# A change to a kernel

A Trainium2 kernel in raw Bass. Each change is traced through the code before it is run; then its result is given, and at the end why.

## The inputs

From the reference program:

~~~python
D_MODEL = 1024
BATCH = 1
SEQ = 256
DEPTH = 1
DEC_BATCH = 8
DEC_SEQ = 8
PAST_LEN = 1024
PAGE_SIZE = 128
HEAD_DIM = 64
N_HEADS = D_MODEL // HEAD_DIM
A_HEADS = N_HEADS // 2
B_HEADS = N_HEADS - A_HEADS
B_KV_HEADS = 2
B_GROUP = B_HEADS // B_KV_HEADS
A_PATTERNS = ((128, 1), (512, 4), (2048, 16))
A_BUF_MAX = 2048
CMP_LEN = 32
CMP_STRIDE = 16
CMP_HID = 256
SEL_BLOCK = 64
SEL_TOPN = 16
WIN = 512
BAND_BLOCK = 128
SEL_QBLOCK = 16
ROPE_THETA = 500000.0
ROT_DIM = HEAD_DIM // 4
ATTN_SCALE = HEAD_DIM ** -0.5
PEER_HEADS = 8
PEER_KEYS = 128
PEER_EXPERTS = PEER_KEYS * PEER_KEYS
PEER_DK = 256
PEER_TOPK = 16
PEER_CHUNK = 256
LN_EPS = 1e-5
DN_ALPHA = (2 * DEPTH) ** 0.25
DN_BETA = (8 * DEPTH) ** -0.25
PROJ_SIZES = (A_HEADS * HEAD_DIM,) * 3 + (B_HEADS * HEAD_DIM,) + (B_KV_HEADS * HEAD_DIM,) * 6 + (3 * B_HEADS,)
PROJ_DIM = sum(PROJ_SIZES)
kernel_name = 'hymba_longnet_nsa_peer'
~~~

The reference program's inputs, by name, type and shape:

~~~text
x_prompt: float32 [1, 256, 1024]
x_sample: float32 [8, 8, 1024]
cache_a_k: float32 [1, 8, 1024, 8, 64]
cache_a_v: float32 [1, 8, 1024, 8, 64]
cache_cmp_k: float32 [1, 80, 128, 2, 64]
cache_cmp_v: float32 [1, 80, 128, 2, 64]
cache_sel_k: float32 [1, 80, 128, 2, 64]
cache_sel_v: float32 [1, 80, 128, 2, 64]
cache_win_k: float32 [1, 8, 512, 2, 64]
cache_win_v: float32 [1, 8, 512, 2, 64]
page_table: int32 [8, 8]
w_in: float32 [1, 1024, 2840]
w_o: float32 [1, 1024, 1024]
cmp_pe_k: float32 [1, 32, 64]
cmp_w1_k: float32 [1, 2048, 256]
cmp_w2_k: float32 [1, 256, 64]
cmp_pe_v: float32 [1, 32, 64]
cmp_w1_v: float32 [1, 2048, 256]
cmp_w2_v: float32 [1, 256, 64]
ln1_g: float32 [1, 1024]
ln1_b: float32 [1, 1024]
ln2_g: float32 [1, 1024]
ln2_b: float32 [1, 1024]
peer_wq: float32 [1, 1024, 2048]
peer_k1: float32 [1, 8, 128, 128]
peer_k2: float32 [1, 8, 128, 128]
peer_u: float32 [1, 16384, 1024]
peer_v: float32 [1, 16384, 1024]
~~~

## The kernel

This version passes the check below. Parts that the changes do not touch are left out, as marked.

~~~python
from contextlib import ExitStack
import numpy as np
import concourse.bass as bass
from concourse import mybir
F32 = mybir.dt.float32
F32R = mybir.dt.float32r
BF16 = mybir.dt.bfloat16
I32 = mybir.dt.int32
U32 = mybir.dt.uint32
ALU = mybir.AluOpType
ACT = mybir.ActivationFunctionType
AX = mybir.AxisListType
class Names:
    pass
P = 128
D = 1024
KD = D // P
SEQ = 256
NB = 8
NT = 8
ROWS = SEQ + NB * NT
TILES = 3
RT = [P, P, NB * NT]
PAST = 1024
# ... lines 25 to 30 left out
ROT = HD // 4
HALF = ROT // 2
# ... lines 33 to 54 left out
def project_block(nc, d, t, s):
    with ExitStack() as ctx:
        sb = lambda n, sh, dt=F32: ctx.enter_context(nc.sbuf_tensor(n, sh, dt))
        xT = t.big[:, 0:KD * ROWS].rearrange("p (k n) -> p k n", k=KD)
# ... lines 59 to 155 left out
        def _(act):
            def evac(n):
                if n:
                    act.wait_ge(s["evac"], 3 * n)
                for i in range(TILES):
# ... lines 161 to 168 left out
                    src = ps[3 * (n % 2) + i]
# ... lines 170 to 193 left out
        def _(ve):
            cos = lambda i: c0[:, P + HALF * i:P + HALF * (i + 1)]
            sin = lambda i: c0[:, P + HALF * (TILES + i):P + HALF * (TILES + i + 1)]
            def split(u):
                n, x = steps[u]
                c = 2 * WCOLS[n]
                ve.wait_ge(s["w_hi"], u + 1)
                if n == 0:
                    k = slice(2 * x, 2 * x + 2)
                    ve.tensor_tensor(xh[:, k, ROWS:HWC], xT[:, k, SEQ:ROWS], xh[:, k, SEQ:ROWS].bitcast(F32), ALU.subtract)
                    ve.tensor_tensor(xl[:, k], xT[:, k, 0:SEQ], xh[:, k, 0:SEQ].bitcast(F32), ALU.subtract)
                if u >= 2:
                    ve.wait_ge(s["w_used"], u - 1)
                ve.tensor_tensor(wl[:, u % 2, 0:c], w[u % 3][:, 0:c], wh[:, u % 2, 0:c].bitcast(F32), ALU.subtract).then_inc(s["w_lo"], 1)
# ... lines 208 to 218 left out
            def turn_rope(i):
# ... lines 220 to 224 left out
                x1, x2 = z[:, :, 0:HALF], z[:, :, HALF:ROT]
# ... lines 226 to 270 left out
def keep_copy(gp, d, s, c):
    b, x = c // 10, c % 10
    r = slice(32 * (x % 4), 32 * (x % 4 + 1))
    if x < 4:
        dst, src = d.keep_ak[b, r], d.a_k[b, r, :, NT:PAST]
    elif x < 8:
        r = slice(r.start, min(r.stop, P - 1))
        dst, src = d.keep_av[b, r], d.a_v[b, r.start + 1:r.stop + 1]
    elif x == 8:
        dst, src = d.keep_wk[b], d.w_k[b, :, NT:512]
    else:
        dst, src = d.keep_wv[b], d.w_v[b, 2:P]
    gp.dma_start(dst, src).then_inc(s["kept"], 16)
def load_cmp_pages(eng, t, d, s, slot, first, places=range(PAGES)):
# ... lines 285 to 288 left out
def compress_block(nc, d, t, s):
    with ExitStack() as ctx:
        sb = lambda n, sh, dt=F32: ctx.enter_context(nc.sbuf_tensor(n, sh, dt))
# ... lines 292 to 311 left out
        def _(pe):
            pe.wait_ge(s["w1"], 64)
            def hidden(u):
                b, a = units[u]
                pe.wait_ge(s[f"cmp_pg{b % 2}"], 16 * PAGES * (b // 2 + 1))
                if u >= 2:
                    pe.wait_ge(s["cmp_gelu"], 2 * (u - 1))
                pages_n = PAGES if b else PAGES + 3
                n = 8 * pages_n
                for h in range(2):
                    for c in range(CMP_W1):
                        rhs = pages[:, b % 2, 0:pages_n, a, :, c % 8, :].rearrange("p g k b -> p k g b")
                        o = ph[u % 2][:, h, :, 1:1 + n] if c < 8 else ph[u % 2][:, h, :, 0:n]
                        mm = pe.matmul(o.rearrange("p k (g b) -> p k g b", b=8), w1[a][:, c, h * P:(h + 1) * P], rhs,
                                       start=(c == 0), stop=(c == CMP_W1 - 1), skip_group_check=True)
                mm.then_inc(s["cmp_hid"], 1)
# ... lines 328 to 398 left out
NSEL = 17
def attention_block(nc, d, t, s, front):
    with ExitStack() as ctx:
        sb = lambda n, sh, dt=F32: ctx.enter_context(nc.sbuf_tensor(n, sh, dt))
# ... lines 403 to 429 left out
        x1 = wk[0:64, 512:512 + NB * NSEL]
# ... lines 431 to 438 left out
        bank = lambda i: t.psum[:, i]
        KINDS = ["A", "cmp", "sel", "win"]
        units = [(i, c, k) for i in range(2) for c in range(4) for k in KINDS]
        NU = len(units)
# ... lines 443 to 638 left out
        def _(act):
# ... lines 640 to 646 left out
            def p_out(u):
# ... lines 648 to 651 left out
                src = bank(4 + u % 2)[0:kr, :].rearrange("p (e x q) -> p e x q", e=2, x=2)[:, :, 0:nk, :]
# ... lines 653 to 717 left out
        def _(ve):
# ... lines 719 to 795 left out
            ve.tensor_copy(x1[:], bank(2)[0:64, 0:NB * NSEL]).then_inc(s["i_pc"], 1)
            ve.wait_ge(s["i_mm"], 4)
            ve.tensor_scalar(imp[:], bank(7)[0:64, 0:NB * NSEL].rearrange("p (b j) -> p b j", j=NSEL)[:, :, 14:0:-1], -1.0, None, ALU.mult).then_inc(s["i_sel"], 1)
# ... lines 799 to 807 left out
            ve.tensor_tensor(pen[:, :, 1:15], ca[0:64, CA_RV:CA_RV + 14].unsqueeze(1).broadcast_to([64, NB, 14]),
                             tif[:].unsqueeze(2).broadcast_to([64, NB, 14]), ALU.is_equal).then_inc(s["i_sel"], 1)
            ve.wait_ge(s["i_sel"], 3 + 2 * NB)
            ve.tensor_scalar(pen[:, :, 1:15], pen[:, :, 1:15], NEG, None, ALU.mult).then_inc(s["i_pen"], 1)
# ... lines 812 to 816 left out
            def negmax(b, n):
# ... lines 818 to 820 left out
                ve.tensor_reduce(z, v, AX.X, ALU.max, negate=True).then_inc(s["s_max"], 1)
            def normed(b):
# ... lines 823 to 827 left out
                ve.tensor_tensor(stB[:, b, :, 3], stB[:, b, :, 2], gs[:, b, 1:3], ALU.mult).then_inc(s["s_fac"], 1)
# ... lines 829 to 833 left out
                ve.tensor_scalar(z, o[0:64, P:2 * P], gs[:, b, 0:1], None, ALU.mult).then_inc(s["s_branch"], 1)
                ve.tensor_scalar(oA[:, q, :], o[:, 0:P], stA[:, b, 2:3], None, ALU.mult)
                ve.wait_ge(s["s_branch"], 2 * b + 1)
                ve.scalar_tensor_tensor(z, o[0:64, 2 * P:3 * P], stB[:, b, 0, 3:4], z, ALU.mult, ALU.add).then_inc(s["s_branch"], 1)
                ve.wait_ge(s["s_branch"], 2 * b + 2)
                ve.scalar_tensor_tensor(z, o[0:64, 3 * P:4 * P], stB[:, b, 1, 3:4], z, ALU.mult, ALU.add).then_inc(s["s_normed"], 1)
# ... lines 840 to 867 left out
TOPK = 16
PAIRS = [TOPK // (a + 1) for a in range(8)]
POFF = [sum(PAIRS[:a]) for a in range(9)]
NPAIR = POFF[8] + 8
HU = 2 * NH + NH // 2
LOW = -3e38
class Norm:
    def __init__(self, s, first, x, psum, y, lnp, bn, mv):
        self.s, self.first, self.x, self.psum, self.y, self.lnp, self.bn, self.mv = s, first, x, psum, y, lnp, bn, mv
    def moments(self, ve, i):
        s, T, r = self.s, self.first + i, RT[i]
        x, y, bn, mv = self.x(i), self.y(i), self.bn, self.mv
        for h in range(2):
            c = slice(512 * h, 512 * (h + 1))
            ve.scalar_tensor_tensor(y[:, c], x[:, c], ALPHA, self.psum(i, h), ALU.mult, ALU.add).then_inc(s["ln_sum"], 1)
# ... lines 883 to 890 left out
        ve.tensor_scalar(mv[0:r, i, 2:3], mv[0:r, i, 1:2], EPS, None, ALU.add).then_inc(s["ln_var"], 1)
# ... lines 892 to 895 left out
    def factors(self, ve, i):
# ... lines 897 to 900 left out
        ve.scalar_tensor_tensor(mv[:, 3:4], mv[:, 0:1], -1.0, mv[:, 2:3], ALU.mult, ALU.mult).then_inc(s["ln_fac"], 1)
# ... lines 902 to 905 left out
    def gain(self, eng, i, h):
        s, T, r, c = self.s, self.first + i, RT[i], slice(512 * h, 512 * (h + 1))
        mid, end = [("ln_lg", "ln_l"), ("ln_rg", "ln_r")][h]
        y = self.y(i)[:, c]
        eng.wait_ge(s["ln_scaled"], T + 1)
        if T and h:
            eng.wait_ge(s[end], T)
# ... lines 913 to 918 stand in the diff
        wo = t.big[:].rearrange("p (k n) -> p k n", k=KD)
        xr = sb("x_rows", [P, TILES, D])
        ln = sb("ln1", [P, 2, D])
# ... lines 922 to 928 stand in the diff
        ix = sb("top_idx", [P, 2, 4, TOPK], U32)
        ixf = sb("top_idxf", [P, 2, 4, TOPK])
        i128 = sb("top_idx128", [P, 2, 2, TOPK])
        cv = sb("pair_vals", [P, 2, NPAIR])
        cv2 = sb("pair_vals2", [P, 2, NPAIR])
        ci = sb("pair_ids", [P, 2, 2, NPAIR])
# ... lines 935 to 941 stand in the diff
        den = sb("gate_sum", [P, 2, HU])
        cT = sb("ids_turned", [P, ROWS])
        gT = sb("gates_turned", [P, ROWS])
# ... lines 945 to 949 left out
        OT, x1, ident = t.OT, t.x1, t.c0[:, 0:P]
        bank = lambda i: t.psum[:, i]
        norm = Norm(s, 0, lambda i: xr[0:RT[i], i, :], lambda i, h: bank(2 * i + h)[0:RT[i], :], lambda i: x1[0:RT[i], i, :], ln, bn, mv)
# ... lines 953 to 958 stand in the diff
                sp.dma_start(xr[0:RT[i], i, :], d.x_rows[P * i:P * i + RT[i], :]).then_inc(s["ld_xr"], 16)
# ... lines 960 to 962 left out
            sp.dma_start(ky[:], d.peer_keys).then_inc(s["ld_ky"], 16)
# ... lines 964 to 981 stand in the diff
                    for k in range(KD):
# ... lines 983 to 986 left out
                mm.then_inc(s["o_mm"], 1)
# ... lines 988 to 998 left out
            for g in range(4):
# ... lines 1000 to 1007 left out
                for i, l in by_group[g]:
# ... lines 1009 to 1011 left out
                    for j in range(4):
                        for r0, q in ([(0, 4 * l + j)] if i < 2 else [(0, 4 * l + j), (64, 4 * l + 8 + j)]):
# ... lines 1014 to 1019 stand in the diff
                h = slice(8 * i, min(8 * i + 8, HU))
                n = 16 * (h.stop - h.start)
                pe.transpose(bank(4 + i)[0:n, 0:P], ids[:, h].rearrange("p h k -> p (h k)"), ident)
                pe.transpose(bank(4 + i)[0:n, P:2 * P], bv[:, h].rearrange("p h k -> p (h k)"), ident).then_inc(s["id_turn"], 1)
        @block.scalar
        def _(act):
# ... lines 1026 to 1028 left out
            for x in range(2 * TILES):
                i, c = x // 2, 4 * (x % 2)
                act.wait_ge(s["x_turn"], x + 1)
                act.activation(xT[:, c:c + 4, P * i:P * i + RT[i]], bank(6 + x % 2).rearrange("p (c q) -> p c q", q=P)[:, :, 0:RT[i]],
                               ACT.Copy).then_inc(s["x_out"], 1)
            act.wait_ge(s["x_out"], 6)
            for g in range(4):
                for j in range(4 * g, 4 * g + 4):
                    act.wait_ge(s["q_mm"], j + 1)
                    act.activation(qT[:, j, :], bank(j % 2)[:, 0:ROWS], ACT.Copy).then_inc(s["q_out"], 1)
                for x in by_group[g]:
                    u = units.index(x)
                    act.wait_ge(s["sc_mm"], u + 1)
# ... lines 1042 to 1049 stand in the diff
        def _(gp):
            gp.wait_ge(s["ld_xr"], 80)
            for i in range(TILES):
                norm.gain(gp, i, 1)
            gp.wait_ge(s["ln_r"], TILES)
            for u in range(len(units)):
# ... lines 1056 to 1067 left out
                if u >= 2:
                    gp.wait_ge(s["id_mul"], u - 1)
                gp.tensor_scalar(i128[:, q], z[:, :, 0, :], float(P), None, ALU.mult).then_inc(s["pr128"], 1)
# ... lines 1071 to 1074 left out
                gp.tensor_tensor(ci[:, q, :, POFF[8]:NPAIR], i128[:, q, :, 8:16], z[:, :, 1, 0].unsqueeze(2).broadcast_to([P, 2, 8]), ALU.add)\
                  .then_inc(s["pair"], 1)
                gp.wait_ge(s["pair"], u + 1)
# ... lines 1078 to 1084 stand in the diff
        @block.vector
        def _(ve):
            ve.wait_ge(s["ld_ky"], 32)
            ve.tensor_copy(iop[:], io[:].unsqueeze(2).broadcast_to([P, NPAIR, TOPK])).then_inc(s["g_den"], 1)
            ve.wait_ge(s["g_den"], 1)
            ve.wait_ge(s["ld_xr"], 80)
            for i in range(TILES):
                r = RT[i]
                ve.wait_ge(s["o_mm"], i + 1)
# ... lines 1094 to 1096 left out
            def top16(n, base, src, src2, vals, idxs, names):
                a, b, c = names
                for j in range(n):
                    ve.max(vals(j)[:, 0:8], src(j)).then_inc(s[a], 1)
                ve.wait_ge(s[a], base + n)
                for j in range(n):
                    ve.max_index(idxs(j)[:, 0:8], vals(j)[:, 0:8], src(j))
                    ve.match_replace(src2(j), vals(j)[:, 0:8], src(j), LOW).then_inc(s[b], 1)
# ... lines 1105 to 1107 left out
                ve.wait_ge(s[a + "b"], base + n)
                for j in range(n):
# ... lines 1110 to 1116 stand in the diff
                if u >= 2:
                    ve.wait_ge(s["pair_v"], u - 1)
# ... lines 1119 to 1132 left out
                if u >= 2:
                    ve.wait_ge(s["id_mul"], u - 1)
                ve.tensor_tensor(eq[:, q], iop[:].unsqueeze(1).broadcast_to([P, 2, NPAIR, TOPK]),
                                 bf[:].unsqueeze(2).broadcast_to([P, 2, NPAIR, TOPK]), ALU.is_equal).then_inc(s["id_eq"], 1)
# ... lines 1137 to 1141 left out
            ve.tensor_reduce(den[:, 0], bv[:], AX.X, ALU.add).then_inc(s["g_den"], 1)
# ... lines 1143 to 1145 left out
            ve.tensor_tensor(bv[:], bv[:], over(den[:, 0]), ALU.mult).then_inc(s["g_fin"], 1)
# ... lines 1147 to 1159 left out
            def after(ins):
                step[0] += 1
                ins.then_inc(s["split"], 1)
                ve.wait_ge(s["split"], step[0])
# ... lines 1164 to 1175 left out
NE = 128
GT = 8
GRP = 64
HWC = TILES * P
assert ROWS + RT[2] == HWC
# ... lines 1181 to 1186 stand in the diff
        sb = lambda n, sh, dt=F32: ctx.enter_context(nc.sbuf_tensor(n, sh, dt))
        W = sb("gate_matrix", [P, 2, NE, GRP])
        Wt = sb("gate_tile", [P, 2, P])
        us = t.big[:, 0:2 * D].rearrange("p (s n) -> p s n", s=2)
# ... lines 1191 to 1205 stand in the diff
        Z = sb("sample_weights", [P, 2, 2, 32])
        bn = sb("ln2_bn", [P, 12])
        mv = sb("ln2_mv", [P, TILES, 4])
        block = ctx.enter_context(nc.Block())
        bank = lambda i: t.psum[:, i]
        slot = lambda q: t.psum[:, 2 * q:2 * q + 2].rearrange("p b n -> p (b n)")
        YS, ST, H = bank(4), bank(5), bank(6)
        x1 = lambda i: t.x1[0:RT[i], i, :]
        ident = t.c0[:, 0:P]
        ysl = gr[0:64, 0, 0:512]
        sums = lambda i, h: bank(2 * i + h) if i < 2 else (YS[0:64, :], ysl)[h]
# ... lines 1217 to 1252 stand in the diff
                    sp.wait_ge(s[done], TILES + i + 1)
                    sp.dma_start(d.o_y[P * i:P * i + RT[i], c], x1(i)[:, c]).then_inc(s["st_y"], 16)
            sp.wait_ge(s["st_y"], 96)
        @block.tensor
        def _(pe):
            pe.sem_inc(s["c_mm"], 2)
            pe.sem_inc(s["y_mm"], 1)
            def product1(n, q):
                pe.wait_ge(s["u_lo"], n + 1)
                pe.wait_ge(s["gelu"], n)
                for k in range(KD):
                    kc = slice(k * P, (k + 1) * P)
                    pe.matmul(H[:, 0:SEQ], uh[:, q, kc], x1h[:, k, :], start=(k == 0), stop=False)
# ... lines 1266 to 1274 stand in the diff
                        for h in range(2):
                            mm = pe.matmul(bank(2 * i + h), a[:, q, r], b[:, q, 512 * h:512 * (h + 1)], start=False,
                                           stop=stop and x == 2, skip_group_check=True)
                    if stop:
                        mm.then_inc(s["y_done"], 1)
                if not stop:
                    mm.then_inc(s["y_mm"], 1)
            def gate_rows(c, q):
                out = slot(q)
                pe.wait_ge(s["onehot"], c + 1)
                pe.wait_ge(s["W_out"], c + 1)
                for r in range(GT):
                    mm = pe.matmul(out[:, r * NE:(r + 1) * NE], A[:, q, r, :], E[:, q, r, :], start=True, stop=True)
                mm.then_inc(s["c_mm"], 1)
            def sample_values(b):
                pe.wait_ge(s["v_gates"], b + 1)
                for x in range(UN):
                    pe.wait_ge(s[f"ld_g{x}"], b * 16 + 16 * 17)
                for e in range(2):
                    for g in range(2):
                        for h in range(2):
                            o = 64 * h + 32 * g
                            mm = pe.matmul(YS[o:o + 32, :], Z[:, e, g, :], gr[:, 2 * e + g, 512 * h:512 * (h + 1)], start=False, stop=False,
# ... lines 1298 to 1307 stand in the diff
                        pe.matmul(H[:, 0:SEQ], uh[:, 0, kc], x1h[:, k, :], start=(k == 0), stop=False)
                        pe.matmul(H[:, 0:SEQ], uh[:, 0, kc], x1l[:, k, :], start=False, stop=False)
# ... lines 1310 to 1395 stand in the diff
            def onehots(c, q):
                ve.wait_ge(s["c_mm"], c + 1)
                ve.tensor_tensor(E[:, q], iof.unsqueeze(1).broadcast_to([P, GT, NE]),
                                 t.i2[:, bass.ds(c * GT, GT)].unsqueeze(2).broadcast_to([P, GT, NE]), ALU.is_equal)
                for r in range(GT):
                    one = bass.ds(c * GT + r, 1)
                    ins = ve.tensor_scalar(A[:, q, r], iof, t.i1[:, one], t.gt[:, one], ALU.is_equal, ALU.mult)
                ins.then_inc(s["onehot"], 1)
# ... lines 1404 to 1438 stand in the diff
                    ve.tensor_tensor(hs[:], hs[:], t.sg[:], ALU.mult).then_inc(s["n_gate"], 1)
# ... lines 1440 to 1450 stand in the diff
            for i in range(2):
                ve.wait_ge(s["y_done"], i + 1)
# ... lines 1453 to 1462 left out
        def _(gp):
            def gather_u(m):
                gp.indirect_dma_start(gr[:, m % UN, :], None, d.peer_u_rows, bass.IndirectOffsetOnAxis(t.uix[:, m:m + 1], 0))\
                  .then_inc(s[f"ld_g{m % UN}"], 16)
            def gather_v(b, x):
                r = 32 * (x % 2) + 2 * b + x // 2
                gp.indirect_dma_start(gr[:, x, :], None, d.peer_v.rearrange("a p n -> (a p) n"), bass.IndirectOffsetOnAxis(t.vix[:, r:r + 1], 0))\
                  .then_inc(s[f"ld_g{x}"], 16)
# ... lines 1471 to 1476 stand in the diff
            for b in range(16):
                for x in range(UN):
                    if b:
                        gp.wait_ge(s["v_mm"], b)
                    else:
                        gp.wait_ge(s["dots"], 60 + x + 1)
                    gather_v(b, x)
                if b:
                    for e in range(2):
                        ins = gp.memset(Z[:, e, :, 2 * b - 2 + e], 0.0)
                    ins.then_inc(s["v_clear"], 1)
                else:
                    gp.wait_ge(s["n_turned"], 2)
                gp.wait_ge(s["v_clear"], b + 1)
                for e in range(2):
                    ins = gp.tensor_copy(Z[:, e, :, 2 * b + e], sT[:, 2 * b + e:NS:32])
                ins.then_inc(s["v_gates"], 1)
# ... lines 1494 to 1528 left out
def layouts(x):
# ... lines 1530 to 1536 left out
    qa, ka, va, qb, kc, vc, ks, vs, kw, vw, gl = [w[:, cut[i]:cut[i + 1]] for i in range(11)]
# ... lines 1538 to 1573 left out
s_sel_used s_branch s_normed s_out_turned s_OT i_pc i_mm i_dve i_sel i_pen ld_wo0 ld_wo1 ld_xr ld_ky ld_wq0 ld_wq1 ld_wq2
ld_wq3 o_mm x_turn x_out x_hi x_lo q_mm q_out sc_mm sc_out ln_sum ln_st ln_mean ln_var ln_root ln_fac ln_scaled ln_lg
# ... lines 1576 to 1582 stand in the diff
        s = {n: ctx.enter_context(nc.semaphore(n)) for n in SEMS}
        t = Names()
        t.psum = ctx.enter_context(nc.psum_tensor("psum", [P, 8, 512], F32))
        t.c0 = sb("c0", [P, C0_W])
        t.OT = sb("OT", [P, KD, ROWS])
        t.big = sb("big", [P, KD * D])
# ... lines 1589 to 1598 left out
        with ExitStack() as c1:
            front = {n: c1.enter_context(nc.semaphore(n)) for n in FRONT_SEMS}
# ... lines 1601 to 1609 left out
        attention_block(nc, d, t, s, front)
# ... lines 1611 to 1616 stand in the diff
        t.gt = sb("gates_of", [P, SEQ])
# ... lines 1618 to 1622 left out
def kernel(**inputs):
# ... lines 1624 to 1628 left out
    for n, v in arrays.items():
        d.__dict__[n] = nc.dram_tensor("in_" + n, v.shape, mybir.dt.from_np(v.dtype), kind="ExternalInput").ap()
    for n, shape in OUTS.items():
# ... lines 1632 to 1637 stand in the diff
    new = lambda a: a[SEQ:].reshape(1, NB, NT, -1, HD)
    old = lambda a: a[:SEQ].reshape(1, 1, SEQ, -1, HD)
    kc, vc, vs, vw = [o["o_kv"][:, P * i:P * (i + 1)] for i in range(4)]
# ... lines 1641 to 1651 left out
~~~

## The check

Each version is built for the chip and then run in the instruction-level simulator with its race detector on. The run must end, and the outputs must be finite and agree with the reference within bounds. A version can fail by a data race, a semaphore race, a deadlock, NaN or inf, wrong values, a read of memory that it has not written, or a refusal by the build. The simulator fills memory that was never written with NaN and refuses most reads of bytes that still belong to an earlier tile.

## Change 1, to the kernel above

~~~diff
--- before.py
+++ after.py
@@ -913,6 +913,20 @@
         eng.tensor_tensor(y, y, self.lnp[0:r, 0, c], ALU.mult).then_inc(s[mid], 1)
         eng.wait_ge(s[mid], T + 1)
         eng.tensor_tensor(y, y, self.lnp[0:r, 1, c], ALU.add).then_inc(s[end], 1)
+EARLY, EARLY_R = 32, 16
+def early_hidden(pe, t, s, n, m, u):
+    if not isinstance(n, int) or n >= 2:
+        pe.wait_ge(s["hp_out"], n - 1)
+    for k in range(KD):
+        mm = pe.matmul(t.psum[:, 5 + 2 * m, 0:SEQ], u[:, k * P:(k + 1) * P], t.xT[:, k, 0:SEQ], start=(k == 0), stop=(k == KD - 1))
+    mm.then_inc(s["hp_mm"], 1)
+def early_out(act, d, t, s, n, m, stored=None):
+    act.wait_ge(s["hp_mm"], n + 1)
+    if stored is not None or n >= 2:
+        act.wait_ge(s[f"st_h{m}"], 16 * (n // 2) if stored is None else stored)
+    act.activation(t.hp[:, m], t.psum[:, 5 + 2 * m, 0:SEQ], ACT.Copy).then_inc(s["hp_out"], 1)
+    act.wait_ge(s["hp_out"], n + 1)
+    act.dma_start(d.early[bass.ds(n, 1)].rearrange("a p r -> p (a r)"), t.hp[:, m]).then_inc(s[f"st_h{m}"], 16)
 def route_block(nc, d, t, s):
     with ExitStack() as ctx:
         sb = lambda n, sh, dt=F32: ctx.enter_context(nc.sbuf_tensor(n, sh, dt))
@@ -922,7 +936,7 @@
         wq = sb("wq_ring", [P, 4, KD, P])
         ky = sb("peer_keys", [P, HH, P])
         qT = sb("peer_q", [P, HH, ROWS])
-        xT = sb("x1T", [P, KD, ROWS])
+        xT = t.xT
         sc = sb("peer_scores", [P, 3, 4, P])
         sc2 = sb("peer_scores2", [P, 4, P])
         v = sb("top_vals", [P, 2, 4, TOPK])
@@ -935,7 +949,7 @@
         bi = sb("best_idx", [P, 2, TOPK], U32)
         bf = sb("best_idxf", [P, 2, TOPK], BF16)
         eq = sb("best_onehot", [P, 2, 2, NPAIR, TOPK], BF16)
-        pi = sb("onehot_ids", [P, 2, 2, NPAIR, TOPK])
+        pi = sb("onehot_ids", [P, 2, 2, TOPK, NPAIR])
         iop = sb("iota_wide", [P, NPAIR, TOPK], BF16)
         bv = sb("best_vals", [P, HU, TOPK])
         ids = sb("expert_ids", [P, HU, TOPK])
@@ -953,6 +967,9 @@
         by_group = [[(0, 0), (1, 0)], [(0, 1), (1, 1)], [(0, 2), (1, 2), (2, 0)], [(0, 3), (1, 3), (2, 1)]]
         units = [x for g in by_group for x in g]
         head = lambda u: 8 * units[u][0] + 2 * units[u][1]
+        after_unit = {4: 0, 5: 1, 6: 2}
+        def load_early(sp, n):
+            sp.dma_start(t.big[:, n % 4 * D:(n % 4 + 1) * D], d.peer_u[4 * n]).then_inc(s[f"ld_p{n % 4}"], 16)
         @block.sync
         def _(sp):
             for i in range(TILES):
@@ -964,18 +981,25 @@
             for j in range(HH):
                 if j >= 4:
                     sp.wait_ge(s["q_mm"], j - 3)
+                if j == 8:
+                    sp.wait_ge(s["o_mm"], TILES)
+                    for n in range(4):
+                        load_early(sp, n)
                 sp.dma_start(wq[:, j % 4], d.peer_wq[j]).then_inc(s[f"ld_wq{j % 4}"], 16)
             sp.wait_ge(s["ln_l"], TILES)
             sp.wait_ge(s["ln_r"], TILES)
             sp.dma_start(t.x1[64:P, 2, :], t.x1[0:64, 2, :]).then_inc(s["x1_twice"], 16)
-            for m in range(2):
-                sp.dma_start(t.big[:, m * D:(m + 1) * D], d.peer_u[m]).then_inc(s[f"ld_u{m}"], 16)
-                sp.dma_start(t.big[:, (2 + m) * D:(3 + m) * D], d.peer_v[m]).then_inc(s[f"ld_v2{m}"], 16)
             sp.dma_start(t.big[:, BIG_IOTA:BIG_IOTA + P], d.iota).then_inc(s["iota_in"], 16)
             sp.dma_start(t.big[:, 4 * D:5 * D], d.ln2_g.partition_broadcast(P)).then_inc(s["ld_ln2"], 16)
             sp.dma_start(t.big[:, 5 * D:6 * D], d.ln2_b.partition_broadcast(P)).then_inc(s["ld_ln2"], 16)
+            for n in range(4, EARLY_R):
+                sp.wait_ge(s["hp_mm"], n - 3)
+                load_early(sp, n)
         @block.tensor
         def _(pe):
+            def early(n):
+                pe.wait_ge(s[f"ld_p{n % 4}"], 16 * (n // 4 + 1))
+                early_hidden(pe, t, s, n, n % 2, t.big[:, n % 4 * D:(n % 4 + 1) * D])
             for i in range(TILES):
                 r = slice(P * i, P * i + RT[i])
                 for h in range(2):
@@ -1014,6 +1038,11 @@
                             mm = pe.matmul(bank(2 + u % 2)[r0:r0 + RT[i], j * P:(j + 1) * P], qT[:, q, P * i:P * i + RT[i]], ky[:, q, :],
                                            start=True, stop=True)
                     mm.then_inc(s["sc_mm"], 1)
+                    if u in after_unit:
+                        early(after_unit[u])
+            for n in range(len(after_unit), EARLY_R):
+                early(n)
+            pe.wait_ge(s["hp_out"], EARLY_R)
             pe.wait_ge(s["id_sum"], len(units))
             pe.wait_ge(s["g_fin"], 1)
             for i in range(TILES):
@@ -1042,8 +1071,12 @@
                     if u >= 3:
                         act.wait_ge(s["top2"], 4 * (u - 2))
                     act.activation(sc[:, u % 3], bank(2 + u % 2).rearrange("p (j n) -> p j n", n=P), ACT.Copy).then_inc(s["sc_out"], 1)
+                    if u in after_unit:
+                        early_out(act, d, t, s, after_unit[u], after_unit[u] % 2)
                 if g == 0:
                     act.activation(t.x1h[:], xT[:, :, 0:SEQ], ACT.Copy).then_inc(s["x_hi"], 1)
+            for n in range(len(after_unit), EARLY_R):
+                early_out(act, d, t, s, n, n % 2)
             act.wait_ge(s["g_sub"], 1)
             act.activation(bv[:], bv[:], ACT.Exp).then_inc(s["g_exp"], 1)
         @block.gpsimd
@@ -1078,7 +1111,7 @@
                 gp.wait_ge(s["id_eq"], u + 1)
                 if u >= 2:
                     gp.wait_ge(s["id_sum"], u - 1)
-                gp.tensor_tensor(pi[:, q], eq[:, q], ci[:, q].unsqueeze(3).broadcast_to([P, 2, NPAIR, TOPK]), ALU.mult).then_inc(s["id_mul"], 1)
+                gp.tensor_tensor(pi[:, q].rearrange("p h k n -> p h n k"), eq[:, q], ci[:, q].unsqueeze(3).broadcast_to([P, 2, NPAIR, TOPK]), ALU.mult).then_inc(s["id_mul"], 1)
                 if u == 0:
                     gp.wait_ge(s["x_hi"], 1)
                     gp.tensor_tensor(t.x1l[:], xT[:, :, 0:SEQ], t.x1h[:].bitcast(F32), ALU.subtract).then_inc(s["x_lo"], 1)
@@ -1110,7 +1143,7 @@
                     ve.max_index(idxs(j)[:, 8:16], vals(j)[:, 8:16], src2(j)).then_inc(s[c], 1)
             def ids_of(u):
                 ve.wait_ge(s["id_mul"], u + 1)
-                ve.tensor_reduce(ids[:, head(u):head(u) + 2], pi[:, u % 2].rearrange("p h n k -> p h k n"), AX.X, ALU.add).then_inc(s["id_sum"], 1)
+                ve.tensor_reduce(ids[:, head(u):head(u) + 2], pi[:, u % 2], AX.X, ALU.add).then_inc(s["id_sum"], 1)
             for u in range(len(units)):
                 q = u % 2
                 ve.wait_ge(s["sc_out"], u + 1)
@@ -1181,6 +1214,7 @@
 BIG_HG = 6 * D
 BIG_IOTA = BIG_HG + 4 * SEQ
 UN = 4
+UP = 8
 NS = NB * NT
 def expert_block(nc, d, t, s):
     with ExitStack() as ctx:
@@ -1191,15 +1225,18 @@
         vs = t.big[:, 2 * D:4 * D].rearrange("p (s n) -> p s n", s=2)
         ln = t.big[:, 4 * D:6 * D].rearrange("p (s n) -> p s n", s=2)
         uh, ul = sb("u_hi", [P, 2, D], F32R), sb("u_lo", [P, 2, D], F32R)
+        with ExitStack() as only:
+            A = only.enter_context(nc.sbuf_tensor("gated_i1", [P, 2, GT, P], F32))
+            up = only.enter_context(nc.sbuf_tensor("early_u", [P, 2, D], F32))
         vh, vl = sb("v_hi", [P, 2, D], F32R), sb("v_lo", [P, 2, D], F32R)
         hg = t.big[:, BIG_HG:BIG_HG + 2 * SEQ].rearrange("p (s n) -> p s n", s=2)
         hw = t.big[:, BIG_HG + 2 * SEQ:BIG_HG + 4 * SEQ].rearrange("p (s n) -> p s n", s=2)
         hwh, hwl = sb("gated_hi", [P, 2, SEQ], F32R), sb("gated_lo", [P, 2, SEQ], F32R)
         E = t.OT[:].rearrange("p k n -> p (k n)")[:, 0:2 * GT * NE].rearrange("p (s r j) -> p s r j", s=2, r=GT)
-        A = sb("gated_i1", [P, 2, GT, P])
         iof = t.big[:, BIG_IOTA:BIG_IOTA + P]
         gr = sb("gathered", [P, 4, D])
         junk = sb("products", [P, D], BF16)
+        none = junk[:, 0:512]
         h4 = sb("sample_h4", [P, UN])
         hs = sb("sample_h", [P, 64])
         sT = sb("sample_gated_turned", [P, NS])
@@ -1217,36 +1254,57 @@
         norm = Norm(s, TILES, x1, sums, x1, ln, bn, mv)
         x1h, x1l = t.x1h, t.x1l
         GROUPS, STEPS = SEQ // GRP, GRP // GT
+        NU = NE - EARLY
+        POS = NE // UP
+        def plain(k):
+            return 3 * (k // 4) + k % 4 - 1
         @block.sync
         def _(sp):
-            def load_u(n, m):
+            def load_u(n, p, m):
                 sp.wait_ge(s["u_lo"], n - 1)
-                sp.dma_start(us[:, m], d.peer_u[bass.ds(n, 1)].rearrange("a p n -> p (a n)")).then_inc(s[f"ld_u{m}"], 16)
-            def load_v(n, m):
-                sp.wait_ge(s["v_lo"], n - 1)
-                sp.dma_start(vs[:, m], d.peer_v[bass.ds(n, 1)].rearrange("a p n -> p (a n)")).then_inc(s[f"ld_v2{m}"], 16)
-            def load_w(n, m):
-                sp.wait_ge(s["hw"], n + 1)
-                sp.dma_start(Wt[:, m], d.gate_w[bass.ds(n, 1)].rearrange("a p r -> p (a r)")).then_inc(s[f"ld_w{m}"], 16)
-            for n in range(2, 4):
-                load_u(n, n % 2)
+                sp.dma_start(us[:, m], d.peer_u[bass.ds(p, 1)].rearrange("a p n -> p (a n)")).then_inc(s[f"ld_u{m}"], 16)
+            def load_v(p, m):
+                sp.wait_ge(s["v_lo"], p - 1)
+                sp.dma_start(vs[:, m], d.peer_v[bass.ds(p, 1)].rearrange("a p n -> p (a n)")).then_inc(s[f"ld_v2{m}"], 16)
+            def load_w(p, m):
+                sp.wait_ge(s["hw"], p + 1)
+                sp.dma_start(Wt[:, m], d.gate_w[bass.ds(p, 1)].rearrange("a p r -> p (a r)")).then_inc(s[f"ld_w{m}"], 16)
+            def load_h(e, m):
+                sp.dma_start(t.hp[:, m], d.early[bass.ds(e, 1)].rearrange("a p r -> p (a r)")).then_inc(s[f"ld_h{m}"], 16)
+            for m in range(2):
+                sp.dma_start(us[:, m], d.peer_u[m + 1]).then_inc(s[f"ld_u{m}"], 16)
+            for m in range(2):
+                sp.dma_start(vs[:, m], d.peer_v[m]).then_inc(s[f"ld_v2{m}"], 16)
             for g in range(2):
                 sp.wait_ge(s["W_out"], STEPS * (g + 1) + 2)
                 for x in range(4):
                     n = slice(32 * x, 32 * (x + 1))
                     sp.dma_start(d.gate_w[n, :, GRP * g:GRP * (g + 1)].rearrange("n p r -> p n r"), W[:, g, n, :]).then_inc(s[f"st_w{g}"], 16)
+                load_u(g + 2, 3 + 2 * g, g)
             for g in range(2):
                 sp.wait_ge(s[f"st_w{g}"], 64)
-            for n in range(2):
-                load_w(n, n)
-            with sp.Fori(0, NE // 2 - 2) as i:
-                for m in range(2):
-                    load_w(i * 2 + (m + 2), m)
-                    load_v(i * 2 + (m + 2), m)
-                    load_u(i * 2 + (m + 4), m)
-            for n in range(NE - 2, NE):
-                load_w(n, n % 2)
-                load_v(n, n % 2)
+            for p in range(2):
+                load_w(p, p)
+            for m in range(2):
+                sp.wait_ge(s[f"st_h{m}"], 8 * EARLY)
+            for m in range(2):
+                load_h(m, m)
+            def body(i, k, left):
+                p = i * UP + k
+                if left > 2:
+                    load_w(p + 2, k % 2)
+                    load_v(p + 2, k % 2)
+                n = i * 6 + plain(k)
+                if k % 4 == 0 and left > 8:
+                    sp.wait_ge(s["hw"], p + 3)
+                    load_h(i * 2 + (k // 4 + 2), k // 4)
+                elif k % 4 and left > 4 + (k % 4 == 3):
+                    load_u(n + 4, p + (5 if k % 4 < 3 else 6), plain(k) % 2)
+            with sp.Fori(0, POS - 1) as i:
+                for k in range(UP):
+                    body(i, k, NE)
+            for k in range(UP):
+                body(POS - 1, k, UP - k)
             for i in range(TILES):
                 for h, done in enumerate(("ln_l", "ln_r")):
                     c = slice(512 * h, 512 * (h + 1))
@@ -1266,9 +1324,9 @@
                     pe.matmul(H[:, 0:SEQ], uh[:, q, kc], x1l[:, k, :], start=False, stop=False)
                     mm = pe.matmul(H[:, 0:SEQ], ul[:, q, kc], x1h[:, k, :], start=False, stop=(k == KD - 1))
                 mm.then_inc(s["h_mm"], 1)
-            def product2(n, q, stop):
-                pe.wait_ge(s["hw_lo"], n + 3)
-                pe.wait_ge(s["v_lo"], n + 1)
+            def product2(p, q, stop):
+                pe.wait_ge(s["hw_lo"], p + 3)
+                pe.wait_ge(s["v_lo"], p + 1)
                 for i in range(2):
                     r = slice(i * P, (i + 1) * P)
                     for x, (a, b) in enumerate(((hwh, vh), (hwh, vl), (hwl, vh))):
@@ -1298,10 +1356,13 @@
                                            skip_group_check=True)
                 mm.then_inc(s["v_mm"], 1)
             for g in range(GROUPS):
-                with pe.Fori(0, STEPS // 2) as i:
-                    for q in range(2):
-                        gate_rows(i * 2 + (STEPS * g + q), q)
-                if g == 0:
+                with pe.Fori(0, STEPS // 4) as i:
+                    for x in range(2):
+                        for q in range(2):
+                            gate_rows(i * 4 + (STEPS * g + 2 * x + q), q)
+                        pe.wait_ge(s[f"ld_e{x}"], i * 16 + (32 * g + 16))
+                        early_hidden(pe, t, s, i * 2 + (EARLY_R + 4 * g + x), x, up[:, x])
+                if g == 1:
                     pe.wait_ge(s["u_lo"], 1)
                     for k in range(KD):
                         kc = slice(k * P, (k + 1) * P)
@@ -1310,86 +1371,92 @@
                         mm = pe.matmul(H[:, 0:SEQ], ul[:, 0, kc], x1h[:, k, :], start=False, stop=(k == KD - 1))
                     mm.then_inc(s["h_mm"], 1)
             product1(1, 1)
-            pe.wait_ge(s["zero"], 2)
+            pe.wait_ge(s["zero"], 1)
             pe.wait_ge(s["W_out"], GROUPS * STEPS + 2)
             for i in range(5):
-                mm = pe.matmul(bank(i), hwh[:, 1, 0:P], vh[:, 1, 0:512], start=True, stop=False, skip_group_check=True)
+                mm = pe.matmul(bank(i), none[:, 0:P], none, start=True, stop=False, skip_group_check=True)
             mm.then_inc(s["y_mm"], 1)
-            def body(half, n, k, i):
-                product2(n, k % 2, False)
-                product1(n + 2, k % 2)
-                if half and k == UN - 1:
-                    sample_values(i)
             for half in range(2):
                 if half:
                     pe.wait_ge(s["n_gate"], 1)
                     pe.transpose(ST[0:64, 0:P], hs[:], ident).then_inc(s["n_turn"], 1)
-                with pe.Fori(0, NE // 2 // UN - half) as i:
-                    for k in range(UN):
-                        body(half, i * UN + (NE // 2 * half + k), k, i)
-            sample_values(NE // 2 // UN - 1)
-            for k in range(UN):
-                product2(NE - UN + k, k % 2, k == UN - 1)
-                if k < UN - 2:
-                    product1(NE - UN + k + 2, k % 2)
+                with pe.Fori(0, POS // 2 - half) as i:
+                    for k in range(UP):
+                        product2(i * UP + (NE // 2 * half + k), k % 2, False)
+                        if k % 4:
+                            product1(i * 6 + (NU // 2 * half + plain(k) + 2), plain(k) % 2)
+                        if half and k % 4 == 3:
+                            sample_values(i * 2 + k // 4)
+            for k in range(UP):
+                if k % 4 == 0:
+                    sample_values(14 + k // 4)
+                product2(NE - UP + k, k % 2, k == UP - 1)
+                if k % 4 and plain(k) + 2 < 6:
+                    product1(NU - 6 + plain(k) + 2, plain(k) % 2)
         @block.scalar
         def _(act):
             act.sem_inc(s["W_out"], 2)
-            def u_hi(n, q, w):
+            def u_hi(q, w):
                 act.wait_ge(s[f"ld_u{q}"], w)
                 act.activation(uh[:, q], us[:, q], ACT.Copy).then_inc(s["u_hi"], 1)
-            def v_hi(n, q, w):
-                act.wait_ge(s[f"ld_v2{q}"], w)
-                act.wait_ge(s["y_mm"], n + 1)
+            def v_hi(p, q):
+                act.wait_ge(s[f"ld_v2{q}"], (p - q) * 8 + 16)
+                act.wait_ge(s["y_mm"], p + 1)
                 act.activation(vh[:, q], vs[:, q], ACT.Copy).then_inc(s["v_hi"], 1)
-            def W_out(c, g, i, q):
+            def W_out(c, g, r, q):
                 act.wait_ge(s["c_mm"], c + 3)
-                act.activation(W[:, g % 2, :, bass.ds(i * (2 * GT) + q * GT, GT)], slot(q).rearrange("p (r j) -> p j r", j=NE), ACT.Copy)\
+                act.activation(W[:, g % 2, :, bass.ds(r, GT)], slot(q).rearrange("p (r j) -> p j r", j=NE), ACT.Copy)\
                   .then_inc(s["W_out"], 1)
-            def loads(n, k):
-                return (n - k % 2) * 8 + 16
             def hidden(n, q):
                 act.wait_ge(s["h_mm"], n + 1)
-                act.wait_ge(s["hw"], n + 1)
                 act.activation(hg[:, q], H[:, 0:SEQ], ACT.Gelu_apprx_tanh).then_inc(s["gelu"], 1)
-            u_hi(0, 0, 16)
-            u_hi(1, 1, 16)
+            def hidden_early(e, m):
+                act.wait_ge(s[f"ld_h{m}"], (e - m) * 8 + 16)
+                act.activation(t.hp[:, m], t.hp[:, m], ACT.Gelu_apprx_tanh).then_inc(s["gelu_p"], 1)
             for g in range(GROUPS):
                 if g >= 2:
                     act.wait_ge(s[f"st_w{g - 2}"], 64)
-                with act.Fori(0, STEPS // 2) as i:
-                    for q in range(2):
-                        W_out(i * 2 + (STEPS * g + q), g, i, q)
+                with act.Fori(0, STEPS // 4) as i:
+                    for x in range(2):
+                        for q in range(2):
+                            W_out(i * 4 + (STEPS * g + 2 * x + q), g, i * (4 * GT) + (2 * x + q) * GT, q)
+                        early_out(act, d, t, s, i * 2 + (EARLY_R + 4 * g + x), x, i * 16 + (8 * EARLY_R + 32 * g))
                 if g == 0:
+                    u_hi(0, 16)
+                    u_hi(1, 16)
+                if g == 1:
                     hidden(0, 0)
-            def body(half, n, k, i, end=UN):
+            hidden_early(0, 0)
+            def body(i, p, k, n, half, left=NE):
                 q = k % 2
-                v_hi(n, q, loads(n, k))
-                act.wait_ge(s["hw"], n + 3)
+                v_hi(p, q)
+                act.wait_ge(s["hw"], p + 3)
                 act.activation(hwh[:, q, :], hw[:, q, :], ACT.Copy).then_inc(s["hw_hi"], 1)
-                if end > 2:
-                    u_hi(n + 2, q, loads(n + 2, k))
-                if not half and k == UN - 1:
-                    act.wait_ge(s["dots"], n + 1)
-                    act.activation(hs[:, bass.ds(i * UN, UN)], h4[:], ACT.Copy).then_inc(s["dots_kept"], 1)
-                if end > 1:
-                    hidden(n + 1, 1 - q)
+                m = plain(k) % 2
+                if k % 4 and left > 2 + (k % 4 > 1):
+                    u_hi(m, (n - m) * 8 + 32)
+                if not half and k % 4 == UN - 1:
+                    act.wait_ge(s["dots"], p + 1)
+                    act.activation(hs[:, bass.ds(i * UP + (k - 3), UN)], h4[:], ACT.Copy).then_inc(s["dots_kept"], 1)
+                if k % 4 and left > 1:
+                    hidden(n + 1, 1 - m)
+                if k % 4 == 3 and left > 1:
+                    hidden_early(i * 2 + (POS * half + k // 4 + 1), 1 - k // 4)
             for half in range(2):
                 if half:
                     act.wait_ge(s["dots_kept"], 17)
                     act.activation(hs[:], hs[:], ACT.Gelu_apprx_tanh).then_inc(s["n_gelu"], 1)
-                with act.Fori(0, NE // 2 // UN - half) as i:
-                    for k in range(UN):
-                        body(half, i * UN + (NE // 2 * half + k), k, i)
-            for k in range(UN):
-                body(1, NE - UN + k, k, None, UN - k)
+                with act.Fori(0, POS // 2 - half) as i:
+                    for k in range(UP):
+                        body(i, i * UP + (NE // 2 * half + k), k, i * 6 + (NU // 2 * half + plain(k)), half)
+            for k in range(UP):
+                body(POS // 2 - 1, NE - UP + k, k, NU - 6 + plain(k), 1, UP - k)
             for i in range(TILES):
                 norm.root(act, i)
                 norm.scale(act, i)
         @block.vector
         def _(ve):
-            for z in (hwh[:, 1, 0:P], vh[:, 1, 0:512]):
-                ve.memset(z.bitcast(F32), 0.0).then_inc(s["zero"], 1)
+            ve.memset(none, 0.0).then_inc(s["zero"], 1)
             ve.wait_ge(s["iota_in"], 16)
             ve.sem_inc(s["hw"], 2)
             ve.sem_inc(s["hw_lo"], 2)
@@ -1404,35 +1471,43 @@
             def u_lo(n, q):
                 ve.wait_ge(s["u_hi"], n + 1)
                 ve.tensor_tensor(ul[:, q], us[:, q], uh[:, q].bitcast(F32), ALU.subtract).then_inc(s["u_lo"], 1)
-            def v_lo(n, q):
-                ve.wait_ge(s["v_hi"], n + 1)
+            def v_lo(p, q):
+                ve.wait_ge(s["v_hi"], p + 1)
                 ve.tensor_tensor(vl[:, q], vs[:, q], vh[:, q].bitcast(F32), ALU.subtract).then_inc(s["v_lo"], 1)
-            u_lo(0, 0)
-            u_lo(1, 1)
-            with ve.Fori(0, GROUPS * STEPS // 2) as i:
-                for q in range(2):
-                    onehots(i * 2 + q, q)
-            def body(half, n, k, i, end=UN):
-                q = k % 2
-                ve.wait_ge(s["gelu"], n + 1)
-                ve.wait_ge(s["hw_lo"], n + 1)
-                ve.wait_ge(s[f"ld_w{q}"], (n - q) * 8 + 16)
-                ve.tensor_tensor(hw[:, q, 0:P], hg[:, q, 0:P], Wt[:, q], ALU.mult)
-                ve.tensor_tensor(hw[:, q, P:SEQ].rearrange("p (g r) -> p g r", g=2), hg[:, q, P:SEQ].rearrange("p (g r) -> p g r", g=2),
-                                 W[:, :, bass.ds(n, 1), :].rearrange("p g a r -> p g (a r)"), ALU.mult).then_inc(s["hw"], 1)
-                v_lo(n, q)
-                ve.wait_ge(s["hw_hi"], n + 1)
+            for g in range(GROUPS):
+                with ve.Fori(0, STEPS // 2) as i:
+                    for q in range(2):
+                        onehots(i * 2 + (STEPS * g + q), q)
+                if g == 1:
+                    u_lo(0, 0)
+                    u_lo(1, 1)
+            def body(i, p, k, n, half, left=NE):
+                q, m = k % 2, plain(k) % 2
+                if k % 4:
+                    ve.wait_ge(s["gelu"], n + 1)
+                    src = hg[:, m]
+                else:
+                    ve.wait_ge(s["gelu_p"], i * 2 + (POS * half + k // 4 + 1))
+                    src = t.hp[:, k // 4]
+                ve.wait_ge(s["hw_lo"], p + 1)
+                ve.wait_ge(s[f"ld_w{q}"], (p - q) * 8 + 16)
+                ve.tensor_tensor(hw[:, q, 0:P], src[:, 0:P], Wt[:, q], ALU.mult)
+                ve.tensor_tensor(hw[:, q, P:SEQ].rearrange("p (g r) -> p g r", g=2), src[:, P:SEQ].rearrange("p (g r) -> p g r", g=2),
+                                 W[:, :, bass.ds(p, 1), :].rearrange("p g a r -> p g (a r)"), ALU.mult).then_inc(s["hw"], 1)
+                v_lo(p, q)
+                ve.wait_ge(s["hw_hi"], p + 1)
                 ve.tensor_tensor(hwl[:, q], hw[:, q], hwh[:, q].bitcast(F32), ALU.subtract).then_inc(s["hw_lo"], 1)
-                if end > 2:
-                    u_lo(n + 2, q)
+                if k % 4 and left > 2 + (k % 4 > 1):
+                    u_lo(n + 2, m)
                 if not half:
-                    ve.wait_ge(s[f"ld_g{k}"], (n - k) * 4 + 16)
-                    if k == 0:
-                        ve.wait_ge(s["dots_kept"], i)
-                    ve.tensor_tensor_reduce(junk[:], gr[:, k], t.x1[:, 2, :], 1.0, 0.0, ALU.mult, ALU.add, h4[:, k:k + 1]).then_inc(s["dots"], 1)
+                    ve.wait_ge(s[f"ld_g{k % 4}"], (p - k % 4) * 4 + 16)
+                    if k % 4 == 0:
+                        ve.wait_ge(s["dots_kept"], i * 2 + k // 4)
+                    ve.tensor_tensor_reduce(junk[:], gr[:, k % 4], t.x1[:, 2, :], 1.0, 0.0, ALU.mult, ALU.add, h4[:, k % 4:k % 4 + 1]).then_inc(s["dots"], 1)
             ve.wait_ge(s["x1_twice"], 16)
             ve.sem_inc(s["dots_kept"], 1)
             ve.wait_ge(s["W_out"], GROUPS * STEPS + 2)
+            ve.wait_ge(s["y_mm"], 2)
             for half in range(2):
                 if half:
                     ve.wait_ge(s["n_gelu"], 1)
@@ -1440,11 +1515,11 @@
                     ve.wait_ge(s["n_turn"], 1)
                     ve.tensor_copy(sT[0:64, :], ST[0:64, 0:NS]).then_inc(s["n_turned"], 1)
                     ve.tensor_copy(sT[64:P, :], ST[0:64, NS:P]).then_inc(s["n_turned"], 1)
-                with ve.Fori(0, NE // 2 // UN - half) as i:
-                    for k in range(UN):
-                        body(half, i * UN + (NE // 2 * half + k), k, i)
-            for k in range(UN):
-                body(1, NE - UN + k, k, None, UN - k)
+                with ve.Fori(0, POS // 2 - half) as i:
+                    for k in range(UP):
+                        body(i, i * UP + (NE // 2 * half + k), k, i * 6 + (NU // 2 * half + plain(k)), half)
+            for k in range(UP):
+                body(POS // 2 - 1, NE - UP + k, k, NU - 6 + plain(k), 1, UP - k)
             ve.wait_ge(s["ld_ln2"], 32)
             ve.wait_ge(s["v_mm"], 16)
             ve.tensor_copy(ysl, YS[64:P, :]).then_inc(s["y_low"], 1)
@@ -1471,6 +1546,10 @@
             for m in range(UN):
                 gather_u(m)
             gp.memset(Z[:], 0.0).then_inc(s["v_clear"], 1)
+            for n in range(EARLY_R, EARLY):
+                if n >= EARLY_R + 2:
+                    gp.wait_ge(s["hp_mm"], n - 1)
+                gp.dma_start(up[:, n % 2], d.peer_u[4 * n]).then_inc(s[f"ld_e{n % 2}"], 16)
             for m in range(UN, 64):
                 gp.wait_ge(s["dots"], m - UN + 1)
                 gather_u(m)
@@ -1576,7 +1655,8 @@
 ln_l ln_rg ln_r top topr topb top2 ixf be ber beb bei pr128 pair pair_v bf g_sub g_exp g_den g_fin id_eq id_mul id_sum
 id_turn id_out split y_done ld_u0 ld_u1 ld_v20 ld_v21 ld_ln2 y_low u_hi u_lo v_hi v_lo h_mm gelu hw hw_hi hw_lo y_mm c_mm
 W_out onehot zero iota_in st_y""".split()
-LATE_SEMS = """x1_twice ld_g0 ld_g1 ld_g2 ld_g3 dots dots_kept n_gelu n_gate n_turn n_turned v_mm v_clear v_gates st_w0 st_w1 ld_w0 ld_w1""".split()
+LATE_SEMS = """x1_twice ld_g0 ld_g1 ld_g2 ld_g3 dots dots_kept n_gelu n_gate n_turn n_turned v_mm v_clear v_gates st_w0 st_w1 ld_w0 ld_w1
+ld_p0 ld_p1 ld_p2 ld_p3 ld_e0 ld_e1 hp_mm hp_out st_h0 st_h1 ld_h0 ld_h1 gelu_p""".split()
 def build(nc, d, upto=9):
     with ExitStack() as ctx:
         sb = lambda n, sh, dt=F32: ctx.enter_context(nc.sbuf_tensor(n, sh, dt))
@@ -1611,6 +1691,8 @@
         att.close()
         s.update({n: ctx.enter_context(nc.semaphore(n)) for n in LATE_SEMS})
         t.x1 = sb("x1", [P, TILES, D])
+        t.xT = sb("x1T", [P, KD, ROWS])
+        t.hp = sb("early_hidden", [P, 2, SEQ])
         t.x1h, t.x1l = sb("x1_hi", [P, KD, SEQ], F32R), sb("x1_lo", [P, KD, SEQ], F32R)
         t.i1 = sb("i1", [P, SEQ])
         t.i2 = sb("i2", [P, SEQ])
@@ -1632,6 +1714,7 @@
         d.__dict__[n] = nc.dram_tensor(n, shape, F32, kind="ExternalOutput").ap()
     d.gate_rows = nc.dram_tensor("gate_rows", (NB * NT, 24), F32, kind="Internal").ap()
     d.gate_w = nc.dram_tensor("gate_w", (NE, P, P), F32, kind="Internal").ap()
+    d.early = nc.dram_tensor("early_hidden_of", (EARLY, P, SEQ), F32, kind="Internal").ap()
     build(nc, d)
     r = run_bass_kernel_spmd(nc, [{"in_" + n: v for n, v in arrays.items()}], core_ids=[0]).results[0]
     o = {n: r[n] for n in OUTS}
~~~

### Trace

1. Hunks in order.
- New `early_hidden`/`early_out`: PSUM banks 5 and 7, `t.hp`, DRAM `d.early`, `hp_mm`, `hp_out`, `st_h0/1`.
- `xT = t.xT`, now allocated in `build`.
- `pi` becomes [.., TOPK, NPAIR]; writer and reducer views are swapped.
- Route SP: `load_early` into `t.big` slots 0..3 (`ld_p0..3`); the u and v preloads are removed.
- Route PE and ACT: early tiles 0..15, then `hp_out >= 16` before the id transposes.
- Expert: `A` and `up` are allocated in an inner `ExitStack` closed before `vh, vl`; `none = junk[:, 0:512]`.
- Expert SP: new load schedule, plus `load_h`.
- Expert PE: early tiles 16..31 in the gate loop, zero matmuls from `none`, main loop in steps of 8.
- Expert ACT: `hidden` loses its `hw` wait; `hidden_early` is new.
- Expert DVE: `hg[:, m]` or `t.hp` as source; new `y_mm >= 2` wait.
- GpSimd loads `up`. New semaphores, `t.xT`, `t.hp`, `d.early`.

2. Route, `t.big` against `wo`. Does `load_early` overwrite `wo` while it is read? `sp.wait_ge(s["o_mm"], TILES)` precedes loads 0..3. Load n≥4 waits `hp_mm >= n - 3`, the completion of tile n−4 in the same slot. Both hazards are closed. The writes to slots 4 and 5 follow the `o_mm` wait on the same queue.

3. Route, banks 5 and 7. Bank 7 held the x transposes, and ACT's `wait_ge(s["x_out"], 6)` precedes `q_out` and `sc_out`, on which the score matmuls depend (lines 1009 to 1011 are left out). Tile n≥2 waits `hp_out >= n - 1`. The id transposes into `bank(4 + i)` follow `hp_out >= 16`. `t.hp[:, m]` is rewritten after `st_h{m} >= 16 * (n // 2)`: n=2 gives 16, n=15 gives 112. Each store is issued only after the previous one on that slot has landed, so each value has one meaning.

4. `pi`. GpSimd writes [p, h, n, k] through the transposed view and DVE reduces over the innermost NPAIR. The sum equals the old one.

5. Aliasing: `vh`/`vl` may take the bytes of `A`/`up`, each 2·1024·4 = 8 KiB. First `vh` write: `v_hi(0, 0)` waits `y_mm >= 1`, which the initial `sem_inc` already meets. On ACT it follows the last `W_out`, which waited `c_mm >= 34`, the end of all 32 `gate_rows` reads of `A`. It also follows `early_out(31)`, which waited `hp_mm >= 32`. `vl` is written after `v_hi >= 1`, so it follows the last read of `up`. The zero matmuls read `none`, not `vh`. Every first access to `vh` and `vl` is a write. `A` is fully written by `onehots` and `up` by DMA before their reads.

6. Early tiles 16..31. n = 2i + 16 + 4g + x with i in 0..1. PE waits `ld_e{x} >= 16i + 32g + 16`: n=16 gives 16, n=31 gives 64, the eighth... corrected: n=31 is g=3, i=1, giving 128, the eighth load on slot 1. GpSimd waits `hp_mm >= n - 1`, so tile n−2 is done before `up` is refilled. ACT's `stored` is 16i + 128 + 32g: n=16 gives 128 (eight route stores), n=31 gives 240 = 16·15. The final value is 256 = `8 * EARLY`, which SP waits for before `load_h`. Gate slots use banks 0..3 and `H` is bank 6, so there is no clash. `ST` (bank 5) is written only at half 1.

7. Gate-phase progress. ACT after g=0 runs `u_hi` on loads issued first by SP. After g=1 it runs `hidden(0, 0)`, needing `h_mm >= 1`, which PE gives after g=1 once `u_lo >= 1`. DVE runs `u_lo(0)`, `u_lo(1)` after onehots 0..15. SP's `load_u(2, 3, 0)` waits `u_lo >= 1` after the g=0 stores are issued, and those `u_lo` need no SP work beyond the first loads. The g=1 stores then follow `W_out >= 18`. `product1(1, 1)` needs `u_lo >= 2` and `gelu >= 1`. No cycle forms.

8. Indices. `plain(k)` for k=1,2,3,5,6,7 is 0..5. Plain n=0..3 are tiles 1, 2, 3, 5, matching the preloads `m + 1` and `3 + 2g`. In the loop, k=1 loads n=4 from tile 6, k=2 loads n=5 from 7, k=3 loads n=6 from 9. In the tail only k=1 (left 7) and k=2 (left 6) load, n=94, 95 from tiles 126, 127; k=3 fails 5 > 5. ACT's tail `u_hi` runs for k=1,2,3,5, that is n+2 = 92..95, with wait (n−m)·8+32: n=0 gives 32, the second load. PE's tail `product1` covers 92..95, continuing from half 1's last, 6·6+48+5+2 = 91. `sample_values` runs 0..13 in the loop, then 14 and 15.

9. The removed `hw` wait in `hidden`. `hidden(n+1)` writes `hg[:, 1-m]`, last read by DVE for plain n−1, at an earlier position. In the same body ACT has already waited `hw >= p + 3`, which covers position p. That closes it. `uh[:, m]` is rewritten for n+2 after `hidden(n)` waited `h_mm >= n + 1`, and `ul` follows through `u_hi`.

10. `t.hp` ring. Early e sits at position 4e in slot e%2. SP at p=0 waits `hw >= 3` (position 0 consumed) and loads e=2 into slot 0; at p=4 it loads e=3. The last loop trip i=14 loads 30 and 31. In the tail, left is at most 8, so nothing more is loaded. ACT at k=3 runs e=2i+1 in slot 1, and at k=7 runs e=2i+2 in slot 0, wait (e−m)·8+16: e=2 gives 32. The next load on a slot needs DVE's use, which follows the gelu, so the semaphore cannot overshoot. DVE waits `gelu_p >= e + 1`. The first `load_h` follows both stores at 256.

11. Main-loop progress, first trips. SP at p=1 waits `hw >= 4`, `v_lo >= 2`, then `u_lo >= 3`, which is DVE's `u_lo(2)` at p=1. That needs ACT's `u_hi` at p=1 with `ld_u0 >= 32`, already loaded. ACT's `v_hi(1)` needs `y_mm >= 2` from the zero matmuls, and `v_hi(2)` needs `product2(0)`. ACT's `hidden(1)` needs only `product1(1)`. At p=2 `hidden(2)` needs `product1(2)`, issued after `product2(1)`. Every wait points backwards. `dots_kept`: DVE at p=4 waits for 1, which its own increment meets; `h4[:, 3]` is the only column copied last. ACT waits `dots >= p + 1` at p=3.

12. `h4` examined further. At p=4 DVE's wait `dots_kept >= 1` is met by `ve.sem_inc(s["dots_kept"], 1)` alone, not by ACT's copy of `h4`. The old code had the same offset: wait i with an initial 1. An indirect order is needed. ACT issues the copy at the end of body 3, and DVE's write of `h4[:, 0]` at p=4 follows `hw_hi >= 5` and `gelu_p >= 2`, both from later ACT instructions. The Trainium skill's page "PSUM — Partial Sum Buffer" gives ScalarE a strict FIFO queue, but no completion order for a read is stated. The offset is a constant of the passing version, where `hw_hi` of the next tile stood in the same position.

13. `none`. It is bf16, both matmul operands are bf16, and N=512 fills one bank. It is written by the memset and read after `zero >= 1`. `junk` is rewritten only after `y_mm >= 2`.

14. Space. `xT` (10 KiB) and `hp` (2 KiB) now live through the expert block, and `A` gives back 8 KiB. The net is +4 KiB there and +2 KiB in route; the total cannot be formed. Thirteen semaphores are added.

15. Weighing. No printed line shows a certain fault. The remaining risks are space, registers for the longer loop bodies, and the reads of `A`/`up` under names released before `vh`/`vl`. The riskiest access is the first `vh` write over `A`, closed by `act.wait_ge(s["c_mm"], c + 3)` at c=31. A pass is forecast.

Verdict before the run: it passes the check (chance of passing: 62 in 100).

### Result

The version passed the check. It also gave the right result on a Trainium2 chip.

## Why change 1 passed

A near version failed with a data race:

~~~text
PsumBankConflict: PSUM bank conflict (core 0): Activation READ(psum) and the earlier PE WRITE(psum) both use PSUM bank 7, partitions 0-31, and nothing orders them: the earlier instruction is PE instruction #2265 and engine Activation is only synchronized with PE instructions through #2255.
Prior Instruction I-6379 :  PE Matmult out=[dt.float32@psum_set+3840:[[4096, 128], [1, 256]]] in=[dt.float32@x1T_set+1600:[[2560, 128], [1, 256]], dt.float32@big_set+1664:[[8192, 128], [1, 128]]] start_tensor_calc=False stop_tensor_calc=False tile_size=(128, 128) tile_position=(0, 0) 
[cut]
~~~

From that version to this one (the hunks that bear on the fault; 3 others are left out):

~~~diff
--- before.py
+++ after.py
@@ -919,5 +919,5 @@
         pe.wait_ge(s["hp_out"], n - 1)
     for k in range(KD):
-        mm = pe.matmul(t.psum[:, 7, SEQ * m:SEQ * (m + 1)], u[:, k * P:(k + 1) * P], t.xT[:, k, 0:SEQ], start=(k == 0), stop=(k == KD - 1))
+        mm = pe.matmul(t.psum[:, 5 + 2 * m, 0:SEQ], u[:, k * P:(k + 1) * P], t.xT[:, k, 0:SEQ], start=(k == 0), stop=(k == KD - 1))
     mm.then_inc(s["hp_mm"], 1)
 def early_out(act, d, t, s, n, m, stored=None):
@@ -925,5 +925,5 @@
     if stored is not None or n >= 2:
         act.wait_ge(s[f"st_h{m}"], 16 * (n // 2) if stored is None else stored)
-    act.activation(t.hp[:, m], t.psum[:, 7, SEQ * m:SEQ * (m + 1)], ACT.Copy).then_inc(s["hp_out"], 1)
+    act.activation(t.hp[:, m], t.psum[:, 5 + 2 * m, 0:SEQ], ACT.Copy).then_inc(s["hp_out"], 1)
     act.wait_ge(s["hp_out"], n + 1)
     act.dma_start(d.early[bass.ds(n, 1)].rearrange("a p r -> p (a r)"), t.hp[:, m]).then_inc(s[f"st_h{m}"], 16)
@@ -1043,4 +1043,5 @@
             for n in range(len(after_unit), EARLY_R):
                 early(n)
+            pe.wait_ge(s["hp_out"], EARLY_R)
             pe.wait_ge(s["id_sum"], len(units))
             pe.wait_ge(s["g_fin"], 1)
~~~

The weakest place is the two-slot PSUM ring between `early_hidden` and `early_out`. PE starts tile n after `pe.wait_ge(s["hp_out"], n - 1)`, which covers ACT's copy of tile n−2 only. ACT may still be copying tile n−1 while PE accumulates tile n.

The rule stands in the Trainium skill's page "PSUM — Partial Sum Buffer": two engines on one bank and quadrant collide even at disjoint columns, with wrong data and an error status. The message enforces the same rule.

The near version put both slots in bank 7, at `SEQ * m`. In its message the PE output starts at 3840 = 7·512 + 256, slot 1, reading `x1T`. The ACT read is cut off; it is likely `early_out`'s copy of slot 0. ACT had waited only `hp_mm >= n + 1`, so it was ordered through #2255 and not #2265.

`t.psum[:, 5 + 2 * m, 0:SEQ]` gives the slots banks 5 and 7, so each bank has one user at a time and the existing wait suffices. Bank 5 is also the target of an id transpose, `bank(4 + i)` at i=1. The added `pe.wait_ge(s["hp_out"], EARLY_R)` holds it until all 16 copies are done; a version without that line alone was not run.

The trace in hindsight. The forecast was right. Steps 3 and 6 decided it: banks 5 and 7, and `hp_out >= n - 1`. One clause of step 11 is false: no column of `h4` is copied last, since ACT copies all four columns, `h4[:]`, in one instruction. Step 12 also places that copy at the end of body 3, though `hidden` and `hidden_early` follow it. The trace never said that the slots need separate banks.

Step 3's order of bank 7 behind the x transposes rested on left-out lines. Step 12 closed `h4` on "a constant of the passing version". What orders it is what that step itself named, the later `gelu_p` and `hw_hi` increments that DVE waits for, behind the copy in ACT's queue; the race detector accepted it. The build settles space, registers and the 13 semaphores; the run with the race detector settles the reuse of the released `A` and `up`.

To carry over. When a change adds a two-slot PSUM ring where PE waits only for the reader of tile n−2, check that the two slots lie in different banks, not in two column halves of one. Then list every other user of the newly taken bank and find the wait that orders it.
